# A change to a kernel

A Trainium2 kernel in raw Bass. Each change is traced through the code before it is run; then its result is given, and at the end why.

## The inputs

From the reference program:

~~~python
D_MODEL = 1024
BATCH = 1
SEQ = 128
DEPTH = 2
DEC_BATCH = 1
DEC_SEQ = 256
PAST_LEN = 128
GRID_W = 64
CHUNK = 128
Q_BLOCK = 128
EPS = 1e-6
ALPHA = (2 * DEPTH) ** 0.25
BETA = (8 * DEPTH) ** -0.25
W_A = D_MODEL // 2
DK_A = 64
DV_A = 64
H_A = W_A // DV_A
HD_B = 64
H_B = (D_MODEL // 2) // HD_B
KV_B = H_B // 4
ROPE_THETA = 10000.0
D_INNER = 2 * D_MODEL
HD_C = 64
H_C = D_INNER // HD_C
NG_C = 4
HPG_C = H_C // NG_C
D_STATE = 128
CONV_W = 3
CONV_CH = D_INNER + 2 * NG_C * D_STATE
D_FF = 2816
N_EXPERTS = 8
TOP_K = 2
D_FF_E = 1408
MIX_SIZES = (W_A, W_A, W_A, W_A, 4 * H_A, H_B * HD_B, KV_B * HD_B, KV_B * HD_B)
SSD_SIZES = (D_INNER, CONV_CH, 2 * H_C)
kernel_name = 'hybrid_mlstm_gqa_ssd_moe_diffusion_step'
~~~

The reference program's inputs, by name, type and shape:

~~~text
x_prompt: float32 [1, 128, 1024]
x_sample: float32 [1, 256, 1024]
cache_k_l0: float32 [1, 128, 2, 64]
cache_v_l0: float32 [1, 128, 2, 64]
state_mlstm_c_l0: float32 [1, 2, 8, 64, 64]
state_mlstm_n_l0: float32 [1, 2, 8, 64]
state_mlstm_m_l0: float32 [1, 2, 8]
state_ssd_l1: float32 [1, 2, 32, 64, 128]
c: float32 [1, 1024]
c_ctx: float32 [1024]
ada_w_l0: float32 [1024, 6144]
ada_b_l0: float32 [6144]
mix_w_in_l0: float32 [1024, 2848]
mlstm_gate_b_l0: float32 [4, 8]
mlstm_norm_g_l0: float32 [512]
q_norm_g_l0: float32 [64]
k_norm_g_l0: float32 [64]
mix_w_out_l0: float32 [1024, 1024]
ln1_g_l0: float32 [1024]
ln1_b_l0: float32 [1024]
ln2_g_l0: float32 [1024]
ln2_b_l0: float32 [1024]
ffn_w1_l0: float32 [1024, 2816]
ffn_w3_l0: float32 [1024, 2816]
ffn_w2_l0: float32 [2816, 1024]
ada_w_l1: float32 [1024, 6144]
ada_b_l1: float32 [6144]
ssd_w_in_l1: float32 [1024, 5184]
ssd_conv_w_l1: float32 [3, 3072]
ssd_conv_b_l1: float32 [3072]
ssd_dt_bias_l1: float32 [2, 32]
ssd_a_log_l1: float32 [2, 32]
ssd_d_l1: float32 [32]
ssd_norm_g_l1: float32 [2048]
ssd_w_out_l1: float32 [2048, 1024]
ln1_g_l1: float32 [1024]
ln1_b_l1: float32 [1024]
ln2_g_l1: float32 [1024]
ln2_b_l1: float32 [1024]
router_w_l1: float32 [1024, 8]
router_b_l1: float32 [8]
moe_w1_l1: float32 [8, 1024, 1408]
moe_w3_l1: float32 [8, 1024, 1408]
moe_w2_l1: float32 [8, 1408, 1024]
~~~

## The kernel

This version passes the check below. Parts that the changes do not touch are left out, as marked.

~~~python
from contextlib import ExitStack
import numpy as np
import concourse.bass as bass
from concourse import mybir
F32 = mybir.dt.float32
BF16 = mybir.dt.bfloat16
F32R = mybir.dt.float32r
I32 = mybir.dt.int32
ALU = mybir.AluOpType
ACT = mybir.ActivationFunctionType
X = mybir.AxisListType.X
P = 128
D = 1024
KB = D // P
TP, TS = 128, 256
T = TP + TS
C = T // P
# ... lines 18 to 20 left out
HA = 8
VA = HD + 1
H_ATT, KV = 8, 2
HC, NG, HPG, NS = 32, 4, 8, 128
FF, FE, NE = 2816, 1408, 8
FFB, FEB = FF // P, FE // P
XBCB = 24
SCALE = HD ** -0.5
# ... lines 29 to 34 stand in the diff
TOKN = 2304
ITEMS = 13
OVER = ITEMS - NE
QA, KA, VAT, KM, VM, OM = 0, 512, 640, 768, 1280, 1792
CI = {}
# ... lines 40 to 46 stand in the diff
PV = {}
# ... lines 48 to 64 left out
def ds(start, size):
    return bass.ds(start, size)
def wide(ap, axis, n):
    u = ap.unsqueeze(axis)
    shape = list(u.shape)
    shape[axis] = n
    return u.broadcast_to(shape)
def build(nc, i, o):
    ctx = ExitStack()
    with ctx:
        def sb(name, shape, dt=F32):
            return ctx.enter_context(nc.sbuf_tensor(name, shape, dt))
# ... lines 77 to 84 left out
        arena = placed("arena", [P, 12 * SLOT])
# ... lines 86 to 89 left out
        xT = sb("xT", [P, KB, T])
        uT = placed("uT", [P, KB, T])
        zT = placed("zT", [P, KB, T])
        sqT = placed("sqT", [P, KB, T])
        uT_r, sqT_r = rounded_blocks("uT"), rounded_blocks("sqT")
# ... lines 95 to 100 left out
        ps = ctx.enter_context(nc.psum_tensor("ps", [P, 8, 512], F32))
        ident = cons[:, CI["ident"][0]:CI["ident"][1]]
        def con(name, rows=P):
            return cons[0:rows, CI[name][0]:CI[name][1]]
        def pv(name, j):
            return pvec[:, PV[name][0] + j:PV[name][0] + j + 1]
        def mod(layer, which, b, grp):
            c = layer * 96 + (which * KB + b) * 2 + grp
            return mods[:, c:c + 1]
        def slot(s):
            return arena[:, s * SLOT:(s + 1) * SLOT]
        def slot_r(s):
            return ring_r[:, s * SLOT:(s + 1) * SLOT]
        class Region:
            def __init__(self, ap, at=0):
                self.ap, self.at, self.end = ap, at, ap.shape[1]
            def take(self, n, rows=P):
                assert self.at + n <= self.end, (self.at, n, self.end)
                self.at += n
                return self.ap[0:rows, self.at - n:self.at]
        class Rounded:
            def __init__(self, name, at):
                self.name, self.at = name, at
            def take(self, n):
                self.at += n
                return rounded(self.name, self.at - n, n)
# ... lines 127 to 145 left out
        sa.at = 0
        pexp = sa.take(2 * 896).rearrange("p (b n) -> p b n", b=2)
        pexpT = sa.take(2 * 896).rearrange("p (b n) -> p b n", b=2)
        sa.at = 0
        kw = sa.take(4 * 512).rearrange("p (u h d) -> p u h d", u=4, h=HA)
        sa.at = 0
# ... lines 152 to 158 left out
        gates32 = ga.take(T, 32)
# ... lines 160 to 172 left out
        gbias = sm.take(1, 32)
# ... lines 174 to 180 left out
        cols = sm.take(4 * 6 * HA).rearrange("p (q u h) -> p q u h", q=4, u=6)
# ... lines 182 to 193 left out
        stdr = sb("stdr", [P, T])
# ... lines 195 to 201 left out
        fh.at = 2 * D
# ... lines 203 to 215 left out
        xdt_end, wb.at = wb.at, xdt_at
# ... lines 217 to 220 left out
        wb.at = xdt_end
# ... lines 222 to 225 left out
        yacc = wb.take(C * 512).rearrange("p (c n) -> p c n", c=C)
# ... lines 227 to 243 left out
        rb = Region(sqT[:, :, :].rearrange("p a b -> p (a b)"))
        rdt, rda, rcum = (rb.take(2 * T, HC).rearrange("p (e t) -> p e t", e=2) for _ in range(3))
# ... lines 246 to 279 stand in the diff
        cnt = rt.take(NE)
        cmp1, cmp2 = (rt.take(C * NE * NE) for _ in range(2))
        have, order = rt.take(16), rt.take(16)
        hot = rt.take(OVER * 16)
        pp2, gg2 = (rt.take(C * 16) for _ in range(2))
# ... lines 285 to 298 stand in the diff
# ... lines 299 to 305 left out
        class Serial:
# ... lines 307 to 312 left out
            def done(self, ins, sem, count):
                ins.then_inc(sem, 1)
                self.eng.wait_ge(sem, count)
            def ready(self, ins, sem, count):
# ... lines 317 to 320 left out
        def _(sp):
# ... lines 322 to 328 left out
            def stream(name):
# ... lines 330 to 343 left out
                for t in range(head + loops * RING, n):
                    sp.wait_ge(*tile_done(first + t - RING))
                    load(name, width, t, t)
            for name, *_ in STAGES:
                stream(name)
# ... lines 349 to 365 stand in the diff
            with sp.If(n_items > NE):
# ... lines 367 to 373 stand in the diff
                sp.wait_ge(S("x_ready"), 3 * KB + (half + 1) * KB // 2)
                sp.dma_start(o["yT"][:, b], xT[:, b, :]).then_inc(S("stored"), 16)
            sp.wait_ge(S("stored"), 32)
            sp.wait_ge(S("ctx_stored"), 16 * 4)
            sp.wait_ge(S("ssd_stored"), 16 * NG)
        @block.gpsimd
        def _(gp):
            step = Serial(gp, S("pool_step"))
            def ada_tile(layer, n, b):
                src = i[f"w_adav{layer}"]
                gp.dma_start(adaw[layer][b], src[n] if isinstance(n, int) else
                             src[ds(n, 1)].rearrange("a p n -> (a p) n")).then_inc(S(f"ada_in{b}"), 16)
            def ada_tiles(layer, n):
                base = (0, ADA_DVE)[layer]
                with gp.Fori(0, n // 2 - 1) as it:
                    for b in range(2):
                        gp.wait_ge(S("ada_used"), it * 2 + (base + b + 1))
                        ada_tile(layer, it * 2 + (b + 2), b)
# ... lines 392 to 397 stand in the diff
            gp.dma_start(cst[:, 0, :, :, :], i["c0n0"]).then_inc(S("misc_in"), 16)
            gp.dma_start(mrow, i["m0"]).then_inc(S("misc_in"), 16)
            gp.dma_start(qkg, i["qk_g"].partition_broadcast(P)).then_inc(S("misc_in"), 16)
            gp.dma_start(normg, i["mlstm_g"].partition_broadcast(P)).then_inc(S("misc_in"), 16)
            ada_tiles(0, ADA_DVE)
            def scale_x(n):
                gp.wait_ge(S("u_ready"), KB * (n + 1))
                step.done(nc.gpsimd.tensor_scalar_mul(xT[:, :, :], xT[:, :, :], ALPHA), S("ax_ready"), n + 1)
            scale_x(0)
# ... lines 407 to 412 stand in the diff
            gp.dma_start(o["new_cn"], cnew).then_inc(S("ctx_stored"), 16)
            gp.wait_ge(S("z_ready"), 1)
            gp.dma_start(crow[1], i["cond"].partition_broadcast(P)).then_inc(S("cond_in"), 16)
            gp.wait_ge(S("x_ready"), KB)
# ... lines 417 to 428 left out
            for g in range(NG):
# ... lines 430 to 449 left out
                if g:
                    gp.wait_ge(S("yn_ready"), g)
                for c in range(C):
                    step.done(nc.gpsimd.tensor_tensor(heads(yacc[:, c, :]), heads(xg[:, g, c, :]),
                                                      wide(dskip[:, hs], 2, HD), ALU.mult),
                              S("yd_ready"), C * g + c + 1)
# ... lines 456 to 463 stand in the diff
            def layer_norm(ln):
                for q in range(4):
                    act.wait_ge(S("dev_ready"), 4 * ln + q + 1)
# ... lines 467 to 472 stand in the diff
                    nc.scalar.activation(xT[:, b, :], zT[:, b, :], ACT.Identity,
                                         bias=pv("ln", (2 * ln + 1) * KB + b),
                                         scale=pv("ln", 2 * ln * KB + b)).then_inc(S("x_ready"), 1)
# ... lines 476 to 478 left out
# ... lines 479 to 486 stand in the diff
# ... lines 487 to 490 left out
            act.sem_inc(S("tok_free"), 2)
# ... lines 492 to 556 left out
            def ffn_split(it, n):
                g = FIRST["up"] + n
                act.wait_ge(ready[g % RING], it * 16 + 16 * (g // RING + 1))
                width = 2048 if n < FFB and not (isinstance(it, int) and it * RING + n >= FFB) else SLOT
                nc.scalar.activation(fwhi[n % 2][:, 0:width], slot(g % RING)[:, 0:width], ACT.Copy) \
                    .then_inc(S("ffw_hi"), 1)
# ... lines 563 to 630 left out
            for g in range(NG):
# ... lines 632 to 641 left out
                for c in range(C):
# ... lines 643 to 661 stand in the diff
# ... lines 662 to 669 left out
# ... lines 670 to 698 stand in the diff
                        act.wait_ge(S("mh_ready"), it * 4 + (f - 1))
                    nc.scalar.activation(sige[:, f % 2, :], ps[:, 2 * (f % 2), 0:FE // 4], ACT.Silu) \
                        .then_inc(S("msilu_ready"), 1)
                def hidden_hi(n):
                    f0, f1 = 4 * n, min(4 * n + 4, FEB)
                    act.wait_ge(S("mhT_mm"), it * 3 + (n + 1))
                    nc.scalar.activation(heT[:, f0:f1, :],
                                         ps[:, 4 + n, 0:(f1 - f0) * P].rearrange("p (f s) -> p f s", s=P),
# ... lines 707 to 714 stand in the diff
                silu(1)
                split(it, 5)
                split(it, 6)
                silu(2)
                split(it, 7)
                split(it, 8)
                hidden_hi(0)
                silu(3)
                split(it, 9)
                hidden_hi(1)
                hidden_hi(2)
                split(it, 10)
# ... lines 727 to 737 stand in the diff
            layer_norm(3)
        @block.vector
        def _(v):
# ... lines 741 to 753 left out
            def ada_loop(n0, n1):
                at = step.n
# ... lines 756 to 764 left out
            def modulations(layer, b0, b1, count):
                for lo, hi, src in ((b0, 2 * ADA_PE, ps[:, 5, :]), (2 * ADA_PE, b1, mods)) \
                        if layer == 0 and b0 == 0 else ((b0, b1, mods),):
                    c0, c1 = layer * 96 + 2 * lo, layer * 96 + 2 * hi
                    bias = pvec[:, PV[f"adab{layer}"][0] + lo:PV[f"adab{layer}"][0] + hi]
# ... lines 770 to 777 left out
            def modulate(layer, half, n, after=None):
                for b in range(KB):
                    if n:
                        v.wait_ge(S("x_ready"), KB * n + b + 1 - (KB if n else 0))
                    for _, t0, t1 in GROUPS:
                        grp = 0 if t0 == 0 else 1
                        u = V.tensor_scalar(uT[:, b, t0:t1], xT[:, b, t0:t1], mod(layer, 3 * half + 1, b, grp),
                                            mod(layer, 3 * half, b, grp), ALU.mult, ALU.add)
                        if grp == 0:
                            step(u)
# ... lines 788 to 799 stand in the diff
                            step(z)
                    step.done(z, S("z_ready"), KB * ln + b + 1)
                    if after:
                        after(b)
                norm_steps(ln)
            def norm_steps(ln):
                v.wait_ge(S("mean_mm"), ln + 1)
                for q in range(4):
                    step.done(V.tensor_tensor(zT[:, 2 * q:2 * q + 2, :], zT[:, 2 * q:2 * q + 2, :],
                                              wide(ps[:, 6, 0:T], 1, 2), ALU.subtract),
                              S("dev_ready"), 4 * ln + q + 1)
                v.wait_ge(S("std_ready"), ln + 1)
                step(V.reciprocal(stdr[:, :], stdr[:, :]))
                for q in range(4):
                    step.done(V.tensor_tensor(zT[:, 2 * q:2 * q + 2, :], zT[:, 2 * q:2 * q + 2, :],
                                              wide(stdr[:, :], 1, 2), ALU.mult), S("norm_ready"), 4 * ln + q + 1)
# ... lines 816 to 1015 left out
            def ffn_split(it, n):
                g = FIRST["up"] + n
                v.wait_ge(S("ffw_hi"), it * RING + (n + 1))
# ... lines 1019 to 1025 stand in the diff
                    .then_inc(S("u_lo"), 1)
            v.sem_inc(S("h_ready"), 2)
# ... lines 1028 to 1041 left out
            at = step.n
# ... lines 1043 to 1054 left out
            def after(b):
# ... lines 1056 to 1058 left out
                if b < 5:
                    for _ in range((3, 3, 3, 3, 4)[b]):
                        ada1_block(0, 6, done)
# ... lines 1062 to 1068 stand in the diff
            step(V.tensor_scalar_mul(acoef, acoef, -1.0))
# ... lines 1070 to 1154 left out
            for g in range(NG):
# ... lines 1156 to 1166 left out
                v.wait_ge(S("cb_ready"), g + 1)
# ... lines 1168 to 1178 stand in the diff
                        e, c = n // 2, 1 + n % 2
                        v.wait_ge(S("inter_mm"), 4 * g + n + 1)
                        step(V.tensor_tensor(heads(inter1), heads(ps[:, (7, 5, 6, 7)[n], :]),
                                             wide(ecumc[:, 3 * e + c, hs], 2, HD), ALU.mult))
                        step.done(V.tensor_tensor(yacc[:, c, :], yacc[:, c, :], inter1, ALU.add),
# ... lines 1184 to 1198 stand in the diff
            v.wait_ge(S("route_mm"), 1)
# ... lines 1200 to 1221 left out
            v.wait_ge(S("route_mm"), 2)
            step(V.tensor_scalar_add(ppos, ps[:, 1, 0:C * NE].rearrange("p (c e) -> p c e", c=C), 1.0))
            step(V.tensor_tensor(ppos, ppos, sel, ALU.mult))
# ... lines 1225 to 1230 stand in the diff
                step(V.tensor_copy(pp2.rearrange("p (c n) -> p c n", c=C)[:, :, NE * j:NE * j + NE], ppos))
# ... lines 1232 to 1237 left out
            step(V.tensor_tensor(hot2, wide(order, 1, OVER), wide(con("irow"), 2, 16), ALU.is_equal))
# ... lines 1239 to 1243 left out
            step(V.tensor_tensor(big2, hot2, wide(con("erow"), 1, OVER), ALU.mult))
            step(V.tensor_reduce(eover, big2, X, ALU.add))
            step(V.tensor_copy(listf[:, NE:ITEMS], eover))
            step(V.tensor_copy(listf[:, 0:NE], con("erow")[:, 0:NE]))
            step(V.memset(listf[:, ITEMS + 2:16], 0.0))
            for src, dst in ((pp2, posi), (gg2, gatei)):
                for c in range(C):
                    step(V.tensor_tensor(big2, hot2, wide(src[:, 16 * c:16 * c + 16], 1, OVER), ALU.mult))
# ... lines 1252 to 1278 stand in the diff
                    V.tensor_tensor(he[:, f * (FE // 4):(f + 1) * (FE // 4)], ps[:, 2 * (f % 2) + 1, 0:FE // 4],
                                    sige[:, f % 2, :], ALU.mult).then_inc(S("mh_ready"), 1)
                def hidden_lo(n):
                    f0, f1 = 4 * n, min(4 * n + 4, FEB)
                    v.wait_ge(S("mhT_hi"), it * 3 + (n + 1))
                    V.tensor_tensor(heTlo[:, f0:f1, :],
# ... lines 1285 to 1292 stand in the diff
                split(it, 7)
                hidden(2)
# ... lines 1295 to 1331 stand in the diff
            def ada(bank, name, t0, n, c0):
                first = FIRST[name] + t0
                with pe.Fori(0, n // RING) as it:
                    for j in range(RING):
                        g = first + j
                        pe.wait_ge(ready[g % RING], it * 16 + 16 * (g // RING + 1))
# ... lines 1338 to 1344 left out
            def layer_norm(ln, between=None):
                for b in range(KB):
                    pe.wait_ge(S("z_ready"), KB * ln + b + 1)
                    m = M.matmul(ps[:, 6, 0:T], onesm[:, :], zT[:, b, :], start=b == 0, stop=b == KB - 1)
                m.then_inc(S("mean_mm"), 1)
                if between:
                    between()
                for b in range(KB):
                    pe.wait_ge(S("sq_ready"), 4 * ln + b // 2 + 1)
                    m = M.matmul(ps[:, 7, 0:T], onesm[:, :], sqT[:, b, :], start=b == 0, stop=b == KB - 1)
                m.then_inc(S("var_mm"), 1)
# ... lines 1356 to 1641 left out
# ... lines 1642 to 1655 stand in the diff
# ... lines 1656 to 1694 left out
            for g in range(NG):
                gate_cols(g)
# ... lines 1697 to 1703 stand in the diff
# ... lines 1704 to 1736 left out
            for c in range(C):
# ... lines 1738 to 1743 left out
                if c == 1:
# ... lines 1745 to 1749 left out
                    for c0 in range(C):
                        m = M.matmul(ps[:, 1, C * NE:(C + 1) * NE], onesf[:, :], sel[:, c0, :],
# ... lines 1752 to 1769 stand in the diff
                                     stop=last and n == 2)
                    return m
                def up(s):
                    f, n = s // 2, s % 2
                    pe.wait_ge(S("split_lo"), it * MOE_TILES + (s + 1))
# ... lines 1775 to 1784 left out
                def turn_h(n, need):
                    pe.wait_ge(S("mh_ready"), it * 4 + need)
# ... lines 1787 to 1805 stand in the diff
                    for f in range(FEB):
                        if n == 0 and f % 4 == 0:
                            pe.wait_ge(S("mhT_lo"), it * 3 + (f // 4 + 1))
                        w = slice(f * 256, (f + 1) * 256)
# ... lines 1810 to 1824 stand in the diff
# ... lines 1825 to 1828 left out
def constants():
    c = np.zeros((P, NCONST), np.float32)
    def put(name, a):
        c[0:a.shape[0], CI[name][0]:CI[name][0] + a.shape[1]] = a
# ... lines 1833 to 1849 left out
    put("pm", ((np.arange(HA) // 2)[:, None] == np.arange(4)[None, :]).astype(np.float32))
# ... lines 1851 to 1856 stand in the diff
# ... lines 1857 to 1921 left out
~~~

## The check

Each version is built for the chip and then run in the instruction-level simulator with its race detector on. The run must end, and the outputs must be finite and agree with the reference within bounds. A version can fail by a data race, a semaphore race, a deadlock, NaN or inf, wrong values, a read of memory that it has not written, or a refusal by the build. The simulator fills memory that was never written with NaN and refuses most reads of bytes that still belong to an earlier tile.

## Change 1, to the kernel above

~~~diff
--- before.py
+++ after.py
@@ -29,6 +29,7 @@
 GROUPS = ((0, 0, TP), (1, TP, T))
 SLOT = 2816
 RING = 4
+MRING = 6
 MOE_TILES = 12
 PAIRS = 3
 TOKW = 288
@@ -40,7 +41,7 @@
 _at = 0
 for _n, _w in (("ident", 128), ("ropec", 128), ("ropes", 128),
                ("iota", 128), ("tri", 128), ("tie", 64), ("selp", 128), ("pm", 4), ("jrow", 16),
-               ("erow", 16), ("irow", OVER)):
+               ("erow", 16), ("irow", OVER), ("tokc", 6), ("dummy", 2)):
     CI[_n] = (_at, _at + _w)
     _at += _w
 NCONST = _at
@@ -246,34 +247,36 @@
         ra.at = 0
         xw = ra.take(4 * 512).rearrange("p (u n) -> p u n", u=4)
         ysq = ra.take(512)
-        utok = sqT_r.rearrange("p a b -> p (a b)").rearrange("p (c n) -> p c n", c=C)
-        rc = Region(zT[:, :, :].rearrange("p a b -> p (a b)"))
-        rcr = Rounded("zT", 0)
-        xe = rcr.take(D).rearrange("p (k s) -> p k s", k=KB)
-        disp = rcr.take(C * P).rearrange("p (c s) -> p c s", c=C)
-        rc.at = rcr.at
-        ye = rc.take(D)
-        comb = rc.take(T)
-        gdisp = stdr[:, :].rearrange("p (c s) -> p c s", c=C)
-        acc = uT
-        rl = Rounded("arena", RING * SLOT)
+        utok = sqT[:, :, :].rearrange("p a b -> p (a b)").rearrange("p (c n) -> p c n", c=C)
+        rs = Region(sqT[:, :, :].rearrange("p a b -> p (a b)"))
+        xrow, ye = rs.take(D), rs.take(D)
+        ytok = utok
+        xe = Rounded("zT", 0).take(D).rearrange("p (k s) -> p k s", k=KB)
+        rc = Region(zT[:, :, :].rearrange("p a b -> p (a b)"), D)
+        disp = rc.take(C * P).rearrange("p (c s) -> p c s", c=C)
+        rl = Rounded("arena", MRING * SLOT)
         whi, wlo = [], []
         for _ in range(PAIRS):
             whi.append(rl.take(SLOT))
             wlo.append(rl.take(SLOT))
-        xelo = rl.take(D).rearrange("p (k s) -> p k s", k=KB)
-        heTlo = rl.take(FEB * P).rearrange("p (f s) -> p f s", f=FEB)
-        utoklo = rl.take(C * D).rearrange("p (c n) -> p c n", c=C)
+        ru_ = Rounded("uT", 0)
+        xelo = ru_.take(D).rearrange("p (k s) -> p k s", k=KB)
+        heTlo = ru_.take(FEB * P).rearrange("p (f s) -> p f s", f=FEB)
         re_ = Region(spare[:, :])
         he = re_.take(FE)
         sige = re_.take(2 * (FE // 4)).rearrange("p (b n) -> p b n", b=2)
         heT = Rounded("spare", re_.at).take(FEB * P).rearrange("p (f s) -> p f s", f=FEB)
         re_.at += FEB * P
         posi = re_.take(C * ITEMS).rearrange("p (c i) -> p c i", c=C)
-        gatei = re_.take(C * ITEMS).rearrange("p (c i) -> p c i", c=C)
+        vals = re_.take(C * 16).rearrange("p (c i) -> p c i", c=C)
+        gatei = vals[:, :, 2:2 + ITEMS]
         listf = re_.take(16)
         routw = re_.take(KB * NE).rearrange("p (k e) -> p k e", k=KB)
         routb = re_.take(NE)
+        found = re_.take(16)
+        rowf = re_.take(1)
+        gslot = re_.take(2)
+        zeros = stdr[:, 2 * P:3 * P]
         rt = Region(spare[:, :])
         logit, sel, ppos, gate, rank, expl = (rt.take(C * NE).rearrange("p (c e) -> p c e", c=C) for _ in range(6))
         vmax, gsum = rt.take(C), rt.take(C)
@@ -285,14 +288,19 @@
         big = rt.take(C * OVER * 16)
         jover, eover = rt.take(OVER), rt.take(OVER)
         lists = sb("lists", [1, 16], I32)
+        rows_in = sb("rows_in", [P, 1], I32)
+        rows_out = sb("rows_out", [P, 1], I32)
+        psf = ps[:, :, :].rearrange("p a b -> p (a b)")
+        u_dram = nc.dram_tensor("u_rows", (C * P + P, D), F32, kind="Internal").ap()
+        y_dram = nc.dram_tensor("y_rows", (C * P + P, D), F32, kind="Internal").ap()
         sems = {}
         def S(name):
             if name not in sems:
                 sems[name] = ctx.enter_context(nc.semaphore(name))
             return sems[name]
-        ready = [S(f"slot_ready{s}") for s in range(RING)]
+        ready = [S(f"slot_ready{s}") for s in range(MRING)]
         TILES = FIRST["ssdo"] + 8
-        moe_base = [16 * sum(t % RING == s for t in range(TILES)) for s in range(RING)]
+        moe_base = [16 * sum(s < RING and t % RING == s for t in range(TILES)) for s in range(MRING)]
         def tile_done(t):
             for name, n, _, per in STAGES:
                 if t < FIRST[name] + n:
@@ -349,17 +357,19 @@
                 if name == "ada0a":
                     sp.dma_start(xT[:, :, :], i["xT"]).then_inc(S("x_in"), 16)
             def load_expert(e, s):
-                sp.dma_start(slot(s % RING), i["w_moe"][e, s] if isinstance(e, int) else
-                             i["w_moe"][ds(e, 1), s].rearrange("a p n -> (a p) n")).then_inc(ready[s % RING], 16)
+                sp.dma_start(slot(s % MRING), i["w_moe"][e, s] if isinstance(e, int) else
+                             i["w_moe"][ds(e, 1), s].rearrange("a p n -> (a p) n")).then_inc(ready[s % MRING], 16)
             for s in range(MOE_TILES):
                 if s < RING:
                     sp.wait_ge(*tile_done(max(t for t in range(TILES) if t % RING == s)))
+                elif s < MRING:
+                    sp.wait_ge(S("y_mm"), 3 * KB)
                 else:
-                    sp.wait_ge(S("split_lo"), s - RING + 1)
+                    sp.wait_ge(S("split_lo"), s - MRING + 1)
                 load_expert(0, s)
             with sp.Fori(1, NE) as it:
                 for s in range(MOE_TILES):
-                    sp.wait_ge(S("split_lo"), it * MOE_TILES + (s - RING + 1))
+                    sp.wait_ge(S("split_lo"), it * MOE_TILES + (s - MRING + 1))
                     load_expert(it, s)
             sp.wait_ge(S("routed"), 1)
             n_items = sp.value_load(lists[0:1, ITEMS:ITEMS + 1], min_val=NE, max_val=ITEMS)
@@ -367,7 +377,7 @@
                 with sp.Fori(NE, n_items) as it:
                     e = sp.value_load(lists[0:1, ds(it, 1)], min_val=0, max_val=NE - 1)
                     for s in range(MOE_TILES):
-                        sp.wait_ge(S("split_lo"), it * MOE_TILES + (s - RING + 1))
+                        sp.wait_ge(S("split_lo"), it * MOE_TILES + (s - MRING + 1))
                         load_expert(e, s)
             for half in range(2):
                 b = slice(half * KB // 2, (half + 1) * KB // 2)
@@ -392,6 +402,7 @@
             gp.dma_start(crow[0], i["cond"].partition_broadcast(P)).then_inc(S("cond_in"), 16)
             for b in range(2):
                 ada_tile(0, b, b)
+            step(nc.gpsimd.memset(zeros, 0.0))
             gp.dma_start(gbias, i["gate_b"]).then_inc(S("misc_in"), 16)
             gp.dma_start(kaT[:, P:2 * P], i["cache_kT"]).then_inc(S("misc_in"), 16)
             gp.dma_start(vcache, i["cache_v"]).then_inc(S("misc_in"), 16)
@@ -407,6 +418,11 @@
             gp.wait_ge(S("qk_ready"), 1)
             gp.dma_start(o["new_k"], knew_v).then_inc(S("ctx_stored"), 16)
             gp.dma_start(o["new_v"], tok0[:, 0, VAT:VAT + P]).then_inc(S("ctx_stored"), 16)
+            for c in range(C + 1):
+                gp.dma_start(y_dram[c * P:(c + 1) * P, :].rearrange("p (a b) -> p a b", b=P),
+                             wide(zeros, 1, KB)).then_inc(S("zeroed"), 16)
+            gp.dma_start(u_dram[C * P:(C + 1) * P, :].rearrange("p (a b) -> p a b", b=P),
+                         wide(zeros, 1, KB)).then_inc(S("zeroed"), 16)
             gp.wait_ge(S("exp_in"), 1)
             gp.dma_start(o["new_m"], mnew).then_inc(S("ctx_stored"), 16)
             gp.wait_ge(S("state_ready"), 1)
@@ -456,8 +472,33 @@
                 gp.wait_ge(S("snew_half"), 2 * g + 2)
                 gp.dma_start(o["new_ssd"][g], snew).then_inc(S("ssd_stored"), 16)
             scale_x(3)
-            gp.wait_ge(S("utok_mm"), 2 * C)
-            step.done(nc.gpsimd.memset(acc[:, :, :], 0.0), S("macc_ready"), 1)
+            def gather(it):
+                gp.wait_ge(S("rows_in_ready"), it + 1)
+                gp.sem_inc(S("pool_turn"), 1)
+                gp.indirect_dma_start(xrow, None, u_dram, bass.IndirectOffsetOnAxis(ap=rows_in[:, :], axis=0)) \
+                    .then_inc(S("xrow_in"), 16)
+            def scatter(it):
+                gp.wait_ge(S("ye_ready"), it * 2 + 2)
+                gp.wait_ge(S("rows_out_ready"), it * 2 + 2)
+                gp.wait_ge(S("y_added"), it * 16 + 16)
+                gp.sem_inc(S("pool_turn"), 1)
+                gp.indirect_dma_start(y_dram, bass.IndirectOffsetOnAxis(ap=rows_out[:, :], axis=0), ye, None,
+                                      compute_op=ALU.add).then_inc(S("y_added"), 16)
+            gp.sem_inc(S("y_added"), 16)
+            gp.wait_ge(S("routed"), 1)
+            n_last = gp.value_load(lists[0:1, ITEMS + 1:ITEMS + 2], min_val=NE - 1, max_val=ITEMS - 1)
+            gp.wait_ge(S("u_stored"), 16 * C)
+            gp.wait_ge(S("zeroed"), 16 * (C + 2))
+            gather(0)
+            with gp.Fori(0, n_last) as it:
+                gp.wait_ge(S("xe_mm"), it * 2 + 2)
+                gather(it + 1)
+                scatter(it)
+            scatter(n_last)
+            gp.wait_ge(S("y_added"), n_last * 16 + 32)
+            gp.sem_inc(S("pool_turn"), 1)
+            for c in range(C):
+                gp.dma_start(ytok[:, c, :], y_dram[c * P:(c + 1) * P, :]).then_inc(S("u_stored"), 16)
         @block.scalar
         def _(act):
             step = Serial(act, S("act_step"))
@@ -467,6 +508,8 @@
                     nc.scalar.activation(sqT[:, 2 * q:2 * q + 2, :], zT[:, 2 * q:2 * q + 2, :], ACT.Square) \
                         .then_inc(S("sq_ready"), 1)
                 act.wait_ge(S("var_mm"), ln + 1)
+                if ln == 0:
+                    act.wait_ge(S("zeroed"), 16 * (C + 2))
                 nc.scalar.activation(stdr[:, :], ps[:, 7, 0:T], ACT.Sqrt, bias=epsc).then_inc(S("std_ready"), 1)
                 for b in range(KB):
                     act.wait_ge(S("norm_ready"), 4 * ln + b // 2 + 1)
@@ -479,8 +522,7 @@
             nc.scalar.activation(crow[0], crow[0], ACT.Silu).then_inc(S("cond_ready"), 1)
             act.wait_ge(S("gate_mm"), 1)
             act.wait_ge(S("misc_in"), 16 * 7)
-            step.done(nc.scalar.activation(gates32, ps[0:32, 2, 0:T], ACT.Identity, bias=gbias),
-                      S("gates_ready"), 1)
+            step(nc.scalar.activation(gates32, ps[0:32, 2, 0:T], ACT.Identity, bias=gbias))
             for q in range(4):
                 act.dma_start((gli, glf)[q % 2][:, q // 2, :], gates32[HA * q:HA * q + HA, :]) \
                     .then_inc(S("gates_moved"), 16)
@@ -643,19 +685,19 @@
                     nc.scalar.activation(zg[:, g % 2, c, :], ps[:, 5 + c, :], ACT.Silu).then_inc(S("zg_ready"), 1)
                 act.wait_ge(S("cb_mm"), g + 1)
                 if g:
-                    act.wait_ge(S("s_w_ready"), 2 * HPG * g)
+                    act.wait_ge(S("pt_ready"), 2 * HA + 2 * HPG * g)
                 nc.scalar.activation(cb, ps[:, 3, 0:T], ACT.Copy).then_inc(S("cb_ready"), 1)
                 for r in range(HPG):
                     h = g * HPG + r
                     for e in range(2):
-                        act.wait_ge(S("s_bc_mm"), 2 * h + e + 1)
+                        act.wait_ge(S("bc_mm"), 2 * HA + 2 * h + e + 1)
                         if h:
-                            act.wait_ge(S("s_w_ready"), 2 * (h - 1) + e + 1)
+                            act.wait_ge(S("pt_ready"), 2 * HA + 2 * (h - 1) + e + 1)
                         for c in range(C):
                             k = nc.scalar.activation(edec[:, e, c * P:(c + 1) * P],
                                                      ps[:, 3 + e, c * P:(c + 1) * P], ACT.Exp,
                                                      bias=ncumc[:, 3 * e + c, h:h + 1])
-                        k.then_inc(S("s_e_ready"), 1)
+                        k.then_inc(S("e_ready"), 1)
                     if r in (2, 4):
                         e = r // 2 - 1
                         act.wait_ge(S("out_mm"), 2 * g + e + 1)
@@ -670,29 +712,34 @@
             step.done(nc.scalar.activation(gsd, gss, ACT.Sqrt, bias=epsc, scale=1.0 / 512), S("yg_std"), NG)
             layer_norm(2)
             def split(it, s):
-                act.wait_ge(ready[s % RING], it * (16 * MOE_TILES // RING) + (moe_base[s % RING] + 16 * (s // RING + 1)))
+                act.wait_ge(ready[s % MRING],
+                            it * (16 * MOE_TILES // MRING) + (moe_base[s % MRING] + 16 * (s // MRING + 1)))
                 if s >= PAIRS or not isinstance(it, int):
                     act.wait_ge(S("w_used"), it * MOE_TILES + (s - PAIRS + 1))
-                nc.scalar.activation(whi[s % PAIRS], slot(s % RING), ACT.Copy) \
+                nc.scalar.activation(whi[s % PAIRS], slot(s % MRING), ACT.Copy) \
                     .then_inc(S("split_hi"), 1)
+            act.wait_ge(S("y_mm"), 3 * KB)
             for s in range(PAIRS):
                 split(0, s)
             act.wait_ge(S("ssd_stored"), 16 * NG)
             act.wait_ge(S("sel_ready"), 2)
             step.done(nc.scalar.activation(expl, expl, ACT.Exp), S("expl_ready"), 1)
-            for n in range(3):
+            for c in range(C):
                 for half in range(2):
-                    act.wait_ge(S("utok_mm"), 2 * n + half + 1)
-                    nc.scalar.activation(utok[:, n, half * 512:(half + 1) * 512],
-                                         ps[:, 2 + half + 2 * n, :], ACT.Copy).then_inc(S("utok_act"), 1)
+                    act.wait_ge(S("utok_mm"), 2 * c + half + 1)
+                    nc.scalar.activation(utok[:, c, half * 512:(half + 1) * 512],
+                                         ps[:, 2 + half + 2 * c, :], ACT.Copy).then_inc(S("utok_act"), 1)
+                act.wait_ge(S("utok_act"), 2 * c + 2)
+                act.dma_start(u_dram[c * P:(c + 1) * P, :], utok[:, c, :]).then_inc(S("u_stored"), 16)
             act.wait_ge(S("routed"), 1)
             n_last = act.value_load(lists[0:1, ITEMS + 1:ITEMS + 2], min_val=NE - 1, max_val=ITEMS - 1)
-            def item(it, last):
+            def expert_in(it):
                 for n in range(2):
                     act.wait_ge(S("xe_mm"), it * 2 + (n + 1))
                     nc.scalar.activation(xe[:, 4 * n:4 * n + 4, :],
-                                         ps[:, 4 + n, :].rearrange("p (k s) -> p k s", k=4), ACT.Copy) \
+                                         ps[:, 5 + n, :].rearrange("p (k s) -> p k s", k=4), ACT.Copy) \
                         .then_inc(S("xe_hi"), 1)
+            def item(it, last):
                 def silu(f):
                     act.wait_ge(S("w_used"), it * MOE_TILES + (2 * f + 1))
                     if f >= 2:
@@ -707,8 +754,10 @@
                                          ACT.Copy).then_inc(S("mhT_hi"), 1)
                 def out(n):
                     act.wait_ge(S("w_used"), it * MOE_TILES + (8 + 2 * n + 2))
-                    nc.scalar.activation(ye[:, n * 512:(n + 1) * 512], ps[:, (7, 4)[n], :], ACT.Copy) \
-                        .then_inc(S("ye_ready"), 1)
+                    if n == 0:
+                        act.wait_ge(S("rows_out_ready"), it * 2 + 2)
+                    nc.scalar.activation(ye[:, n * 512:(n + 1) * 512], ps[:, (7, 4)[n], :], ACT.Identity,
+                                         scale=gslot[:, 1:2]).then_inc(S("ye_ready"), 1)
                 silu(0)
                 split(it, 3)
                 split(it, 4)
@@ -727,11 +776,13 @@
                 split(it, 11)
                 out(0)
                 if not last:
+                    expert_in(it + 1)
                     split(it, MOE_TILES)
                     split(it, MOE_TILES + 1)
                 out(1)
                 if not last:
                     split(it, MOE_TILES + 2)
+            expert_in(0)
             with act.Fori(0, n_last) as it:
                 item(it, False)
             item(n_last, True)
@@ -788,12 +839,12 @@
                     step.done(u, S("u_ready"), KB * n + b + 1)
                     if after:
                         after(b)
-            def layer_norm(layer, half, ln, bank, after=None):
+            def layer_norm(layer, half, ln, src, after=None):
                 v.wait_ge(S("ax_ready"), ln + 1)
                 for b in range(KB):
                     v.wait_ge(S("y_mm"), KB * ln + b + 1)
                     for grp, t0, t1 in GROUPS:
-                        z = V.scalar_tensor_tensor(zT[:, b, t0:t1], ps[:, bank(b), t0:t1],
+                        z = V.scalar_tensor_tensor(zT[:, b, t0:t1], src(b)[:, t0:t1],
                                                    mod(layer, 3 * half + 2, b, grp), xT[:, b, t0:t1],
                                                    ALU.mult, ALU.add)
                         if grp == 0:
@@ -1019,7 +1070,7 @@
                 width = 2048 if n < FFB and not (isinstance(it, int) and it * RING + n >= FFB) else SLOT
                 V.tensor_tensor(slot_r(g % RING)[:, 0:width], slot(g % RING)[:, 0:width],
                                 fwhi[n % 2][:, 0:width].bitcast(F32), ALU.subtract).then_inc(S("ffw_lo"), 1)
-            layer_norm(0, 0, 0, lambda b: b % 4, lambda b: ffn_split(0, b - 4) if b in (4, 5) else None)
+            layer_norm(0, 0, 0, lambda b: ps[:, b % 4, 0:T], lambda b: ffn_split(0, b - 4) if b in (4, 5) else None)
             def u_low(b):
                 v.wait_ge(S("u_hi"), b + 1)
                 V.tensor_tensor(uT_r[:, b, :], uT[:, b, :], sqT_r[:, b, :].bitcast(F32), ALU.subtract) \
@@ -1062,7 +1113,7 @@
                         done += 1
                 if b == 5:
                     modulations(1, 0, 6 * KB, 3)
-            layer_norm(0, 1, 1, lambda b: b % 4, after)
+            layer_norm(0, 1, 1, lambda b: ps[:, b % 4, 0:T], after)
             assert done == 2 * ADA
             modulate(1, 0, 2)
             v.wait_ge(S("soft_log"), 2)
@@ -1168,11 +1219,11 @@
                 for r in range(HPG):
                     h = g * HPG + r
                     for e in range(2):
-                        v.wait_ge(S("s_e_ready"), 2 * h + e + 1)
+                        v.wait_ge(S("e_ready"), 2 * HA + 2 * h + e + 1)
                         if h >= 2:
                             v.wait_ge(S("ysum_mm"), h - 1)
                         step.done(V.tensor_tensor(wdec[:, r % 2, e, :], edec[:, e, :], cb, ALU.mult),
-                                  S("s_w_ready"), 2 * h + e + 1)
+                                  S("pt_ready"), 2 * HA + 2 * h + e + 1)
                     if r == 0:
                         v.wait_ge(S("yd_ready"), C * (g + 1))
                     for n in {3: (0,), 6: (1,), 7: (2, 3)}.get(r, ()):
@@ -1184,15 +1235,14 @@
                                   S("inter_ready"), 4 * g + n + 1)
                 v.wait_ge(S("ysum_mm"), HPG * (g + 1))
                 for c in range(C):
-                    step.done(V.tensor_tensor(yacc[:, c, :], ps[:, c, :], yacc[:, c, :], ALU.add),
-                              S("ybank_ready"), C * g + c + 1)
+                    step(V.tensor_tensor(yacc[:, c, :], ps[:, c, :], yacc[:, c, :], ALU.add))
             close_group(NG - 1)
             group_out(NG - 1)
-            layer_norm(1, 0, 2, lambda b: b % 4)
+            layer_norm(1, 0, 2, lambda b: ps[:, b % 4, 0:T])
             modulate(1, 1, 3)
             def split(it, s):
                 v.wait_ge(S("split_hi"), it * MOE_TILES + (s + 1))
-                V.tensor_tensor(wlo[s % PAIRS], slot(s % RING), whi[s % PAIRS].bitcast(F32), ALU.subtract) \
+                V.tensor_tensor(wlo[s % PAIRS], slot(s % MRING), whi[s % PAIRS].bitcast(F32), ALU.subtract) \
                     .then_inc(S("split_lo"), 1)
             split(0, 0)
             v.wait_ge(S("ssd_stored"), 16 * NG)
@@ -1225,6 +1275,8 @@
             step(V.tensor_scalar_add(ppos, ppos, -1.0))
             step(V.tensor_copy(cnt, ps[:, 1, C * NE:(C + 1) * NE]))
             step(V.tensor_copy(posi[:, :, 0:NE], ppos))
+            step(V.tensor_copy(vals[:, :, 0:2], con("tokc").rearrange("p (c n) -> p c n", c=C)))
+            step(V.memset(vals[:, :, 15:16], 0.0))
             step(V.tensor_copy(gatei[:, :, 0:NE], gate))
             for j in range(2):
                 step(V.tensor_scalar(have[:, NE * j:NE * j + NE], cnt, float(P * (j + 1)), None, ALU.is_gt))
@@ -1252,27 +1304,29 @@
                     step(V.tensor_reduce(dst[:, c, NE:ITEMS], big2, X, ALU.add))
             step(V.tensor_tensor(posi[:, :, NE:ITEMS], posi[:, :, NE:ITEMS], wide(jover, 1, C), ALU.subtract))
             step.done(V.tensor_copy(lists[:, :], listf[0:1, :]), S("routed"), 1)
-            for n in range(3):
-                for half in range(2):
-                    part = slice(half * 512, (half + 1) * 512)
-                    v.wait_ge(S("utok_act"), 2 * n + half + 1)
-                    V.tensor_tensor(utoklo[:, n, part], ps[:, 2 + half + 2 * n, :],
-                                    utok[:, n, part].bitcast(F32), ALU.subtract).then_inc(S("utok_dve"), 1)
             n_last = v.value_load(lists[0:1, ITEMS + 1:ITEMS + 2], min_val=NE - 1, max_val=ITEMS - 1)
             def places(it):
                 for c in range(C):
                     V.tensor_scalar(disp[:, c, :], con("iota"), posi[:, c, ds(it, 1)], None,
                                     ALU.is_equal).then_inc(S("disp_ready"), 1)
-                for c in range(C):
-                    V.tensor_scalar(gdisp[:, c, :], con("iota"), posi[:, c, ds(it, 1)], gatei[:, c, ds(it, 1)],
-                                    ALU.is_equal, ALU.mult).then_inc(S("disp_ready"), 1)
-            def item(it, last):
+            def slot_rows(it):
+                v.wait_ge(S("route_mm"), it + 3)
+                V.tensor_copy(found, ps[:, 6, 384:400]).then_inc(S("rows_step"), 1)
+                v.wait_ge(S("rows_step"), it * 3 + 1)
+                V.tensor_copy(gslot[:, 0:1], found[:, ds(it + 2, 1)]).then_inc(S("rows_step"), 1)
+                V.scalar_tensor_tensor(rowf, found[:, 1:2], con("dummy")[:, 1:2], found[:, 0:1], ALU.mult, ALU.add) \
+                    .then_inc(S("rows_step"), 1)
+                v.wait_ge(S("rows_step"), it * 3 + 3)
+                V.tensor_scalar(rows_in[:, :], rowf, con("dummy")[:, 0:1], None, ALU.add) \
+                    .then_inc(S("rows_in_ready"), 1)
+            def expert_in_lo(it):
                 for n in range(2):
                     v.wait_ge(S("xe_hi"), it * 2 + (n + 1))
                     V.tensor_tensor(xelo[:, 4 * n:4 * n + 4, :],
-                                    ps[:, 4 + n, :].rearrange("p (k s) -> p k s", k=4),
+                                    ps[:, 5 + n, :].rearrange("p (k s) -> p k s", k=4),
                                     xe[:, 4 * n:4 * n + 4, :].bitcast(F32),
                                     ALU.subtract).then_inc(S("xe_lo"), 1)
+            def item(it, last):
                 def hidden(f):
                     v.wait_ge(S("msilu_ready"), it * 4 + (f + 1))
                     v.wait_ge(S("w_used"), it * MOE_TILES + (2 * f + 2))
@@ -1285,8 +1339,18 @@
                                     ps[:, 4 + n, 0:(f1 - f0) * P].rearrange("p (f s) -> p f s", s=P),
                                     heT[:, f0:f1, :].bitcast(F32), ALU.subtract).then_inc(S("mhT_lo"), 1)
                 split(it, 3)
+                if not last:
+                    places(it + 1)
                 hidden(0)
                 split(it, 4)
+                v.wait_ge(S("y_added"), it * 16 + 16)
+                v.wait_ge(S("xrow_in"), it * 16 + 16)
+                v.wait_ge(S("rows_step"), it * 3 + 3)
+                V.tensor_copy(rows_out[:, :], rows_in[:, :]).then_inc(S("rows_out_ready"), 1)
+                V.tensor_copy(gslot[:, 1:2], gslot[:, 0:1]).then_inc(S("rows_out_ready"), 1)
+                if not last:
+                    v.wait_ge(S("rows_out_ready"), it * 2 + 2)
+                    slot_rows(it + 1)
                 split(it, 5)
                 hidden(1)
                 split(it, 6)
@@ -1295,37 +1359,23 @@
                 split(it, 8)
                 hidden_lo(0)
                 hidden(3)
-                v.wait_ge(S("comb_mm"), it + 1)
-                V.tensor_copy(comb, ps[:, 7, 0:T]).then_inc(S("comb_ready"), 1)
                 hidden_lo(1)
                 hidden_lo(2)
                 split(it, 9)
                 split(it, 10)
                 split(it, 11)
                 if not last:
-                    places(it + 1)
+                    expert_in_lo(it + 1)
                     split(it, MOE_TILES)
                     split(it, MOE_TILES + 1)
-                for b in range(KB):
-                    v.wait_ge(S("madd_mm"), it * KB + (b + 1))
-                    V.tensor_tensor(acc[:, b, :], ps[:, (6, 0, 1, 2)[b % 4], 0:T], acc[:, b, :], ALU.add) \
-                        .then_inc(S("macc_ready"), 1)
-                if not last:
                     split(it, MOE_TILES + 2)
-                v.wait_ge(S("macc_ready"), it * KB + (KB + 1))
             places(0)
+            slot_rows(0)
+            expert_in_lo(0)
             with v.Fori(0, n_last) as it:
                 item(it, False)
             item(n_last, True)
-            v.wait_ge(S("ax_ready"), 4)
-            for b in range(KB):
-                for grp, t0, t1 in GROUPS:
-                    z = V.scalar_tensor_tensor(zT[:, b, t0:t1], acc[:, b, t0:t1], mod(1, 5, b, grp), xT[:, b, t0:t1],
-                                               ALU.mult, ALU.add)
-                    if grp == 0:
-                        step(z)
-                step.done(z, S("z_ready"), KB * 3 + b + 1)
-            norm_steps(3)
+            layer_norm(1, 1, 3, lambda b: psf[:, b * T:(b + 1) * T])
         @block.tensor
         def _(pe):
             M = nc.tensor
@@ -1642,14 +1692,14 @@
             def decay_rows(h):
                 for e in range(2):
                     if h:
-                        pe.wait_ge(S("s_e_ready"), 2 * (h - 1) + e + 1)
+                        pe.wait_ge(S("e_ready"), 2 * HA + 2 * (h - 1) + e + 1)
                     M.matmul(ps[:, 3 + e, 0:T], ident[0:HC, h:h + 1].broadcast_to([HC, P]), rcum[:, e, :],
                              start=True, stop=False)
                     M.matmul(ps[:, 3 + e, 0:T], identb16[:, :], wide(maskb16[:, e, :], 1, C),
-                             start=False, stop=True).then_inc(S("s_bc_mm"), 1)
+                             start=False, stop=True).then_inc(S("bc_mm"), 1)
             def head_sums(g, r):
                 h = g * HPG + r
-                pe.wait_ge(S("s_w_ready"), 2 * h + 2)
+                pe.wait_ge(S("pt_ready"), 2 * HA + 2 * h + 2)
                 if r == 0:
                     pe.wait_ge(S("xdt_ready"), 2 * g + 2)
                     if g:
@@ -1697,7 +1747,7 @@
                 if g:
                     turn_y(g - 1)
                 if g:
-                    pe.wait_ge(S("s_e_ready"), 2 * HPG * g)
+                    pe.wait_ge(S("e_ready"), 2 * HA + 2 * HPG * g)
                 for c in range(C):
                     t = slice(c * P, (c + 1) * P)
                     pe.wait_ge(S("bcT_ready"), 8)
@@ -1752,18 +1802,21 @@
                                      start=c0 == 0, stop=c0 == C - 1)
                     m.then_inc(S("route_mm"), 1)
             pe.wait_ge(S("routed"), 1)
-            pe.wait_ge(S("utok_dve"), 6)
+            pe.wait_ge(S("utok_act"), 6)
             n_last = pe.value_load(lists[0:1, ITEMS + 1:ITEMS + 2], min_val=NE - 1, max_val=ITEMS - 1)
+            def find_rows(it):
+                pe.wait_ge(S("disp_ready"), it * C + C)
+                for c in range(C):
+                    m = M.matmul(ps[:, 6, 384:400], disp[:, c, :], vals[:, c, :], start=c == 0, stop=c == C - 1)
+                m.then_inc(S("route_mm"), 1)
+            def expert_in(it):
+                pe.wait_ge(S("xrow_in"), it * 16 + 16)
+                for n in range(2):
+                    for k in range(4):
+                        c0 = (4 * n + k) * P
+                        m = M.transpose(ps[:, 5 + n, k * P:(k + 1) * P], xrow[:, c0:c0 + P], ident)
+                    m.then_inc(S("xe_mm"), 1)
             def item(it, last):
-                pe.wait_ge(S("disp_ready"), it * (2 * C) + C)
-                for b in range(KB):
-                    for c in range(C):
-                        for n, u in enumerate((utok, utoklo)):
-                            m = M.matmul(ps[:, 4 + b // 4, (b % 4) * P:(b % 4 + 1) * P],
-                                         u[:, c, b * P:(b + 1) * P], disp[:, c, :],
-                                         start=c == 0 and n == 0, stop=c == C - 1 and n == 1)
-                    if b % 4 == 3:
-                        m.then_inc(S("xe_mm"), 1)
                 def three(out, xh, xl, wh, wl, first, last):
                     for n, (a, b) in enumerate(((xh, wh), (xh, wl), (xl, wh))):
                         m = M.matmul(out, a, b, start=first and n == 0,
@@ -1787,19 +1840,15 @@
                     for f in range(4 * n, min(4 * n + 4, FEB)):
                         m = M.transpose(ps[:, 4 + n, (f % 4) * P:(f % 4 + 1) * P], he[:, f * P:(f + 1) * P], ident)
                     m.then_inc(S("mhT_mm"), 1)
-                pe.wait_ge(S("macc_ready"), it * KB + 1)
+                if not last:
+                    find_rows(it + 1)
                 for s in range(6):
                     up(s)
                 turn_h(0, 2)
                 up(6)
                 up(7)
                 turn_h(1, 3)
-                pe.wait_ge(S("disp_ready"), it * (2 * C) + 2 * C)
-                for c in range(C):
-                    m = M.transpose(ps[:, 7, c * P:(c + 1) * P], gdisp[:, c, :], ident)
-                m.then_inc(S("comb_mm"), 1)
                 turn_h(2, 4)
-                pe.wait_ge(S("comb_ready"), it + 1)
                 for n in range(4):
                     s = 8 + n
                     pe.wait_ge(S("split_lo"), it * MOE_TILES + (s + 1))
@@ -1810,15 +1859,22 @@
                         m = three(ps[:, (7, 4)[n // 2], (n % 2) * 256:(n % 2 + 1) * 256], heT[:, f, :],
                                   heTlo[:, f, :], whi[s % PAIRS][:, w], wlo[s % PAIRS][:, w], f == 0, f == FEB - 1)
                     m.then_inc(S("w_used"), 1)
-                for b in range(KB):
-                    pe.wait_ge(S("ye_ready"), it * 2 + (1 + b // 4))
-                    if b >= 4:
-                        pe.wait_ge(S("macc_ready"), it * KB + (b - 2))
-                    M.matmul(ps[:, (6, 0, 1, 2)[b % 4], 0:T], ye[:, b * P:(b + 1) * P], comb,
-                             start=True, stop=True).then_inc(S("madd_mm"), 1)
+                    if n == 1 and not last:
+                        pe.wait_ge(S("rows_in_ready"), it + 2)
+                        expert_in(it + 1)
+            find_rows(0)
+            pe.wait_ge(S("rows_in_ready"), 1)
+            expert_in(0)
             with pe.Fori(0, n_last) as it:
                 item(it, False)
             item(n_last, True)
+            pe.wait_ge(S("u_stored"), 2 * 16 * C)
+            pe.wait_ge(S("ye_ready"), n_last * 2 + 2)
+            for b in range(KB):
+                for c in range(C):
+                    q = b * C + c
+                    m = M.transpose(psf[:, q * P:(q + 1) * P], ytok[:, c, b * P:(b + 1) * P], ident)
+                m.then_inc(S("y_mm"), 1)
             layer_norm(3)
 def blocks(w, n):
     w = np.asarray(w)
@@ -1851,6 +1907,8 @@
     put("jrow", np.broadcast_to(np.repeat(np.float32([1, 2]), NE), (P, 16)))
     put("erow", np.broadcast_to(np.tile(np.arange(NE, dtype=np.float32), 2), (P, 16)))
     put("irow", np.broadcast_to(np.arange(OVER, dtype=np.float32), (P, OVER)))
+    put("tokc", np.stack([np.float32(x) for n in range(C) for x in (n * P + a, np.ones(P))], 1))
+    put("dummy", np.stack([np.float32(C * P + a), -np.float32(C * P + a)], 1))
     return c
 def kernel(**inputs):
     from concourse import bacc
~~~

### Trace

1. Hunks in order.
- MRING=6 is added. `tokc` and `dummy` join the constants.
- `utok`, `xrow`, `ye` and `ytok` lie in sqT, `xe` and `disp` in zT, `xelo` and `heTlo` in uT. The arena holds six load slots and six split slots. `vals`, `found`, `rowf` and `gslot` are in spare, `zeros` in stdr, and `u_dram` and `y_dram` in DRAM.
- SP loads experts through six slots.
- Pool clears `zeros`, zero-fills DRAM, gathers, scatter-adds and reads back.
- ACT waits on `zeroed`, merges the SSD semaphores, stores utok rows and scales `ye`.
- DVE drops the combine and adds `slot_rows`, `rows_out` and a `layer_norm` from `psf`.
- PE adds `find_rows` (bank 6), `expert_in` (banks 5, 6) and a final transpose into banks 0 to 5.

2. Arena size. MRING + 2*PAIRS = 6 + 6 = 12 slots, equal to `12 * SLOT`. In uT, 1024 + 11*128 = 2432 of 3072 floats. In zT, 1024 + 384 = 1408. Spare grows by 9+16+1+2 = 28 floats; its size is left out.

3. Load ring. For expert 0, s=0..3 wait `tile_done`, s=4,5 wait `y_mm` 24, and s=6 waits `split_lo` 1. For it=1, s=0 waits 12-5=7, meaning tile 6 of expert 0, the previous user of slot 0. Each slot gets 2 loads per expert, 32 counts. `split(it,12)` waits it*32+base+48, the third load seen from this item. Slots 4 and 5 have base 0, matching `s < RING and ...`. Two loads of one slot are never in flight together.

4. Early writes of whi[0..2] now fall in slots 6, 8 and 10, before ACT waits `ssd_stored`. Could `snew` lie there? Its placement is left out. The added `act.wait_ge(S("y_mm"), 3 * KB)` puts PE's SSD reads first.

5. Row indices. `disp` is [token, slot] as lhsT and `vals` [token,16] as rhs, so bank 6 cols 384:400 hold token, count and gates per slot. A filled slot gives tok - (384+a) + (384+a) = tok. An empty one gives 384+a, at most 511, inside 512 rows and unique per partition. The Trainium skill's DMA page says repeated indices lose additions in one scatter; uniqueness answers that. Both matmul operands are F32.

6. DRAM start. `zeroed` gets 4+1 DMAs = 80, and `16 * (C + 2)` = 80. `zeros` is memset under `step` before those DMAs. ACT overwrites stdr in ln 0 only after `zeroed` 80. Earlier users of stdr are left out. utok rows add 48 to `u_stored`, and Pool waits 48 before gather(0), so xrow may replace utok chunk 0.

7. Scatter chain. `sem_inc` makes `y_added` 16. scatter(0) waits 16 and leaves 32; scatter(n_last) leaves n_last*16+32, which is the final wait. In item it, DVE waits `y_added` it*16+16 before writing rows_out and gslot[1]. ACT waits `rows_out_ready` it*2+2 before writing ye. So ye, its scale and its indices are free of scatter(it-1).

8. Gather chain. gather(it+1) waits `xe_mm` it*2+2 (PE finished xrow) and `rows_in_ready` it+2. DVE rewrites rows_in only after `xrow_in` it*16+16 and `rows_out_ready` it*2+2. `rows_step` runs 1, then 3; for it=1, 4, then 6.

9. Could this ring of waits lock? In item 0 DVE needs `y_added` 16 and `xrow_in` 16, both available. slot_rows(1) needs `route_mm` 4 from find_rows(1), which needs `disp_ready` 6 from places(1), placed before hidden(0). PE increments `w_used` 10 before waiting for gather(1), and ACT out(0) needs exactly 10. DVE has delivered split 11 by then. No cycle appears. In a middle item the same values shift by it. The last item skips all of them.

10. PSUM in the items. find_rows(it+1) writes bank 6 after places(it+1), which follows DVE's read of bank 6 in expert_in_lo(it), itself behind `xe_hi`. turn_h(2) reuses bank 6 after `mh_ready` it*4+4, later than the `found` copy. expert_in(it+1) writes banks 5 and 6 after all three `mhT_lo`. ACT and DVE read 5 and 6 one bank apart, by `xe_hi`. Bank 7's halves are read only after both are written.

11. Merged semaphores. The SSD waits all gain 2*HA=16. The mLSTM increments that should supply 16 are left out. The dropped `gates_ready` and `ybank_ready` were waited by `done` itself; `step` keeps serialising there.

12. Read-back. Pool waits the last `y_added`, then fills ytok, and `u_stored` reaches 96. PE waits 96. PE's xrow reads precede the `w_used` behind `ye_ready`, so sqT is free. `y_mm` was 24, so block b gives 24+b+1, as `KB * ln + b + 1` asks. `ax_ready` 4 comes from scale_x(3).

13. Final PSUM addresses. PE writes q=b*3+c at `psf[:, q*P:(q+1)*P]`. Block 0 is q=0,1,2, columns 0..383 of bank 0, followed by `y_mm` 25. Block 1 begins with q=3, columns 384..511, still bank 0. DVE, on 25, reads `src(0)[:, t0:t1]` in bank 0. Is there a wait by PE between block 0 and q=3? The loop holds only the transposes and `m.then_inc(S("y_mm"), 1)`; `u_stored` and `ye_ready` stand before it. So nothing orders the q=3 write against DVE's reads of bank 0.

14. The same at other blocks. Block 2 ends in bank 2 (768..1151) while block 3 writes 1152..1535 there. Block 4 (1536..1919) shares bank 3 with q=15. Block 6 (2304..2687) ends in bank 5, where block 7 writes. Bytes are disjoint, yet all 128 partitions and the bank coincide. The Trainium skill's PSUM page says TensorE writing and VectorE reading one bank and quadrant together raise a collision even at disjoint columns, with wrong reads. The removed combine used banks (6,0,1,2) with a `macc_ready` wait for each reuse; that wait is gone.

15. Does DVE reading across a bank edge matter alone? Block 2 reads 896..1151 over banks 1 and 2; a read over several banks is allowed on trn2.

16. Weighing. Gather, scatter, ring and counts close on printed lines. What stays open is step 13: PE runs on into bank 0 while DVE is released to read it, with no wait in PE's loop. It is met after the last expert, in the final layer norm. The forecast is an unordered PSUM bank conflict; the doubt is whether byte-disjoint accesses are held against the kernel.

Verdict before the run: it fails with a data race (chance of passing: 42 in 100).

### Result

The version deadlocked.

~~~text
DeadlockException: Deadlock detected!
simulate(): machine quiescent with 19 timeline(s) still parked — deadlock:
  Core 0: PE waits for DVE, DVE waits for ACT, ACT waits for PE.
  The program has branches, so an instruction said to be still to come may never run.
  Core 0: PE is stuck at I-8684 (Matmult, kernel.py:1810): disp_ready (Sem251) is 3 and must be >= 6. DVE I-5232 (TensorScalarPtr, kernel.py:1310) would add 1, but comes 2 instructions after I-5231, where DVE is stuck; 2 more instructions would add to it.
  Core 0: DVE is stuck at I-5231 (TensorTensor, kernel.py:1245): split_hi (Sem209) is 3 and must be >= 4. ACT I-1983 (Activation, kernel.py:719) would add 1, but comes 3 instructions after I-1976, where ACT is stuck; 20 more instructions would add to it.
  Core 0: ACT is stuck at I-1976 (Activation, kernel.py:747): w_used (Sem215) is 0 and must be >= 1. PE I-8723 (Matmult, kernel.py:1822) would add 1, but comes 29 instructions after I-8684, where PE is stuck; 23 more i
~~~

## Trying a fix

Item 0 closes a ring. PE, in `find_rows(it + 1)`, has `disp_ready` 3 from `places(0)` and needs 6. DVE would add the rest in `places(it + 1)`, but stands before it in `split(it, 3)`: `split_hi` is 3, needs 4. ACT stands in `silu(0)`, before its `split(it, 3)`: `w_used` is 0, needs 1. PE adds that in `up(0)`, placed after `find_rows`. The message is cut inside ACT's line. The change put `places(it + 1)` behind `split(it, 3)`. The repair tried here supplies the new `disp` without needing PE's current item. `places` needs only the old `disp` free, which `route_mm` `it + 3` in `slot_rows(it)` proves, so it moves before `split(it, 3)`. Moving `find_rows` instead would disturb its place before PE's other writes. No other printed wait repeats the slip.

~~~diff
--- before.py
+++ after.py
@@ -1339,7 +1339,7 @@
                                     ps[:, 4 + n, 0:(f1 - f0) * P].rearrange("p (f s) -> p f s", s=P),
                                     heT[:, f0:f1, :].bitcast(F32), ALU.subtract).then_inc(S("mhT_lo"), 1)
-                split(it, 3)
                 if not last:
                     places(it + 1)
+                split(it, 3)
                 hidden(0)
                 split(it, 4)
~~~

DVE reaches `places(it + 1)` after `expert_in_lo(it)`, with no wait on the current item, so `disp_ready` reaches 6 and PE goes on to `up(0)`. Counts and space stay equal, and bank 6 was read before `places`. The ring of gather, `w_used` and `ye_ready` recounts as open. The deadlock may have hidden the conflict of step 13 in the final transposes, which stays the main risk, with the values of the scatter behind it. Chance of passing: 60 in 100.

The patched version stopped with an error in the simulator.

~~~text
RuntimeError: Attempt to update semaphore #149 y_added in software dma but it must start at 0 and instead its value is 16
~~~

### A second try, on top of the first

The first deadlock is gone; a fault it hid now shows. Pool's `gp.sem_inc(S("y_added"), 16)` leaves `y_added` at 16 before `scatter(0)`, whose software DMA requires 0. The Trainium skill's DMA page asks for 0 at first DMA use. Without that line, scatter k ends at 16k+16, so `scatter(it)` and DVE wait `it * 16`, and the last wait is `n_last * 16 + 16`. The same slip waits in the read-back: ACT's DMAs leave `u_stored` at 48 before Pool's `ytok` DMAs use it. `zeroed` is counted by Pool's DMAs alone: 80 plus 48 is 128, `16 * (2 * C + 2)`. It needs no further semaphore. Step 13's bank conflict is mended too: one bank per block, `b % 6`, with blocks 6 and 7 waiting `z_ready` 25 and 26.

~~~diff
--- before.py
+++ after.py
@@ -481,9 +481,8 @@
                 gp.wait_ge(S("ye_ready"), it * 2 + 2)
                 gp.wait_ge(S("rows_out_ready"), it * 2 + 2)
-                gp.wait_ge(S("y_added"), it * 16 + 16)
+                gp.wait_ge(S("y_added"), it * 16)
                 gp.sem_inc(S("pool_turn"), 1)
                 gp.indirect_dma_start(y_dram, bass.IndirectOffsetOnAxis(ap=rows_out[:, :], axis=0), ye, None,
                                       compute_op=ALU.add).then_inc(S("y_added"), 16)
-            gp.sem_inc(S("y_added"), 16)
             gp.wait_ge(S("routed"), 1)
             n_last = gp.value_load(lists[0:1, ITEMS + 1:ITEMS + 2], min_val=NE - 1, max_val=ITEMS - 1)
@@ -496,8 +495,8 @@
                 scatter(it)
             scatter(n_last)
-            gp.wait_ge(S("y_added"), n_last * 16 + 32)
+            gp.wait_ge(S("y_added"), n_last * 16 + 16)
             gp.sem_inc(S("pool_turn"), 1)
             for c in range(C):
-                gp.dma_start(ytok[:, c, :], y_dram[c * P:(c + 1) * P, :]).then_inc(S("u_stored"), 16)
+                gp.dma_start(ytok[:, c, :], y_dram[c * P:(c + 1) * P, :]).then_inc(S("zeroed"), 16)
         @block.scalar
         def _(act):
@@ -1344,5 +1343,5 @@
                 hidden(0)
                 split(it, 4)
-                v.wait_ge(S("y_added"), it * 16 + 16)
+                v.wait_ge(S("y_added"), it * 16)
                 v.wait_ge(S("xrow_in"), it * 16 + 16)
                 v.wait_ge(S("rows_step"), it * 3 + 3)
@@ -1376,5 +1375,5 @@
                 item(it, False)
             item(n_last, True)
-            layer_norm(1, 1, 3, lambda b: psf[:, b * T:(b + 1) * T])
+            layer_norm(1, 1, 3, lambda b: ps[:, b % 6, 0:T])
         @block.tensor
         def _(pe):
@@ -1869,10 +1868,11 @@
                 item(it, False)
             item(n_last, True)
-            pe.wait_ge(S("u_stored"), 2 * 16 * C)
+            pe.wait_ge(S("zeroed"), 16 * (2 * C + 2))
             pe.wait_ge(S("ye_ready"), n_last * 2 + 2)
             for b in range(KB):
+                if b >= 6:
+                    pe.wait_ge(S("z_ready"), KB * 3 + (b - 5))
                 for c in range(C):
-                    q = b * C + c
-                    m = M.transpose(psf[:, q * P:(q + 1) * P], ytok[:, c, b * P:(b + 1) * P], ident)
+                    m = M.transpose(ps[:, b % 6, c * P:(c + 1) * P], ytok[:, c, b * P:(b + 1) * P], ident)
                 m.then_inc(S("y_mm"), 1)
             layer_norm(3)
~~~

Both software-DMA semaphores now start at 0 and are raised by Pool's DMAs only. Each scatter still follows the one before, and the earlier waits on `zeroed` lie well before its last 48. PE's new waits are fed by blocks 0 and 1, whose `y_mm` comes first, so they close no ring. What remains is a further hidden fault in the gather, the scatter or their values, none of which has run to the end yet. Chance of passing: 64 in 100.

The patched version passed the check.

The run confirms the moved `places` call and the new counts together; it was not run on a chip. The patch cures both stops that the runs showed. No run tested the `zeroed` or the bank hunk alone, so neither is proven needed. By the printed waits, the ring could also be opened by calling `find_rows(it + 1)` after `up(0)`. The first try's reason against moving `find_rows` does not rule this out: the call would still come before `turn_h(2)`, the next printed write of bank 6. No run tested it, and part of `up` is left out.

## Why change 1 failed

Each engine meets its waits in program order, so a producer must not stand behind a wait that its consumer feeds, directly or through another engine, only after waiting for that producer. Before the change, PE's item began with a wait on `places` of that same item, which DVE had issued near the end of the item before, or before the loop for item 0.

A chip would hang too. The Trainium skill's PSUM page says ScalarE and VectorE queues are strict FIFO and MATMULs start in program order.

The second rule concerns a semaphore that a software DMA raises: it must hold 0 at its first software DMA, so a `sem_inc` beforehand cannot supply a credit; here the wait counts take it up instead.

The trace in hindsight. Step 9 went wrong. It says `disp_ready` 6 comes "from places(1), placed before hidden(0)". That is true, but the neighbour before it, `split(it, 3)`, was not followed to its wait. Step 9 began at DVE's later waits and did not set PE's first wait of the item beside ACT's first, in `silu(0)`. So "No cycle appears" was false. Its closing sentence, "The last item skips all of them", is false too: DVE's waits on `y_added` and `xrow_in` and ACT's waits in `out` stand outside `if not last`, though this plays no part in the deadlock.

Step 7 took the `sem_inc` that "makes `y_added` 16" as a harmless start, followed its counts correctly, and did not ask which kind of DMA raises the semaphore next. Step 12 likewise let `u_stored` reach 96 from DMAs of ACT and then of Pool. By the same rule that was at risk; no run reached it.

Steps 13 and 14 name a further fault, which neither failing run reached. By the printed lines it stands. The patched version lacks it: each block lies within one bank, neighbouring blocks lie in different banks, and PE waits `z_ready` before it reuses banks 0 and 1. Step 16 ranked it first because steps 7 and 9 had closed wrongly.

To carry over. When a wait or its producer is added or moved in a loop body shared by several engines, write down the waits that each engine meets from the start of trip 0 and, for each, everything its producer must pass before it. A producer placed even one call after another wait can close a ring. For each semaphore that a software DMA raises, check too that nothing else has raised it first.
